# A change to a kernel

A Trainium2 kernel in Tile. Each change is traced through the code before it is run; then its result is given, and at the end why.

## The inputs

From the reference program:

~~~python
D_MODEL = 2048
BATCH = 1
SEQ = 256
DEPTH = 1
SB_HEADS = 16
SB_HEAD_DIM = 128
SB_BLOCK = 128
GDN_HEADS = 16
GDN_K_DIM = 128
GDN_V_DIM = 128
GDN_CONV = 4
GDN_CHUNK = 64
D_FF = -(-8 * D_MODEL // (3 * 256)) * 256
EPS = 1e-6
D_SB = SB_HEADS * SB_HEAD_DIM
D_GDN_K = GDN_HEADS * GDN_K_DIM
D_GDN_V = GDN_HEADS * GDN_V_DIM
D_GDN_QKV = 2 * D_GDN_K + D_GDN_V
IN_SPLITS = (D_SB, D_SB, D_SB, D_GDN_QKV, D_GDN_V, GDN_HEADS, GDN_HEADS, D_MODEL, D_MODEL)
IN_OFFSETS = tuple(int(o) for o in np.cumsum(IN_SPLITS)[:-1])
D_IN = int(sum(IN_SPLITS))
kernel_name = 'hybrid_stickbreak_gdn_adaln_block'
_drawn_inputs = setup_inputs
def setup_inputs(seed: int = 0) -> dict:
    key = jax.random.key(seed)
    ks = jax.random.split(key, 20)
    f32 = jnp.float32
    nrm = lambda k, shape, s: jax.random.normal(k, shape, f32) * s
    gain = lambda k, shape: 1.0 + 0.02 * jax.random.normal(k, shape, f32)
    dt = jnp.exp(jax.random.uniform(ks[10], (DEPTH, GDN_HEADS), f32, np.log(1e-3), np.log(1e-1)))
    return {
        'x': nrm(ks[0], (BATCH, SEQ, D_MODEL), 1.0),
        'c': nrm(ks[1], (BATCH, D_MODEL), 1.0),
        'w_mod': nrm(ks[2], (DEPTH, D_MODEL, 6 * D_MODEL), 0.5 * D_MODEL ** -0.5),
        'b_mod': nrm(ks[3], (DEPTH, 6 * D_MODEL), 0.02),
        'norm1_w': gain(ks[4], (DEPTH, D_MODEL)),
        'w_in': nrm(ks[5], (DEPTH, D_MODEL, D_IN), D_MODEL ** -0.5),
        'q_norm_w': gain(ks[6], (DEPTH, SB_HEAD_DIM)),
        'k_norm_w': gain(ks[7], (DEPTH, SB_HEAD_DIM)),
        'conv_w': nrm(ks[8], (DEPTH, GDN_CONV, D_GDN_QKV), GDN_CONV ** -0.5),
        'a_log': jnp.log(jax.random.uniform(ks[9], (DEPTH, GDN_HEADS), f32, 1.0, 16.0)),
        'dt_bias': dt + jnp.log(-jnp.expm1(-dt)),
        'o_norm_w': gain(ks[11], (DEPTH, GDN_V_DIM)),
        'p_a': nrm(ks[12], (DEPTH, D_SB, D_MODEL), D_SB ** -0.5),
        'p_b': nrm(ks[13], (DEPTH, D_GDN_V, D_MODEL), D_GDN_V ** -0.5),
        'w_out': nrm(ks[14], (DEPTH, D_MODEL, D_MODEL), D_MODEL ** -0.5),
        'norm2_w': gain(ks[15], (DEPTH, D_MODEL)),
        'w_gate': nrm(ks[16], (DEPTH, D_MODEL, D_FF), D_MODEL ** -0.5),
        'w_up': nrm(ks[17], (DEPTH, D_MODEL, D_FF), D_MODEL ** -0.5),
        'w_down': nrm(ks[18], (DEPTH, D_FF, D_MODEL), D_FF ** -0.5),
    }
def setup_inputs(seed=0):
    import zlib
    import numpy as np
    out = dict(_drawn_inputs(seed))
    spreads = {}
    factors = {'b_mod': 2.701,
     'norm1_w': 8.0,
     'q_norm_w': 22.054,
     'k_norm_w': 21.933,
     'a_log': 2.87,
     'o_norm_w': 8.0,
     'norm2_w': 8.0}
    for name, (base, spread) in spreads.items():
        noise = np.random.default_rng([zlib.crc32(name.encode()), seed]).standard_normal(out[name].shape)
        drawn = base * np.exp(spread * noise) if base else spread * noise
        out[name] = __import__('jax').numpy.asarray(drawn.astype(out[name].dtype))
    for name, factor in factors.items():
        out[name] = (out[name] * factor).astype(out[name].dtype)
    return out
~~~

## The kernel

This version passes the check below. Parts that the changes do not touch are left out, as marked.

~~~python
from collections import deque
from contextlib import ExitStack
import numpy as np
import concourse.bass as bass
import concourse.tile as tile
from concourse import mybir
F32 = mybir.dt.float32
F32R = mybir.dt.float32r
AF = mybir.ActivationFunctionType
ALU = mybir.AluOpType
AX = mybir.AxisListType
PSUM = bass.MemoryType.PSUM
P = 128
D = 2048
T = 256
NB = T // P
KT = D // P
H = 16
HG = 4
NG = H // HG
# ... lines 21 to 30 stand in the diff
OFF_GQ, OFF_GK, OFF_GV = 6144, 8192, 10240
OFF_Z, OFF_BA, OFF_GA, OFF_GB = 12288, 14336, 14368, 16416
def shape_constants():
    r = np.arange(P)[:, None]
    c = np.arange(P)[None, :]
    q = np.arange(64)[None, :]
    cols = [
        (r == c),
        np.ones((P, P)),
        (r <= c),
        (r > c),
# ... lines 42 to 48 stand in the diff
class Job:
    def __init__(self, w, c0, act, done, kt=KT, chan=False, pump=2, hooks=None, before=None, tag="acc", kb=0):
        self.w, self.c0, self.act, self.done = w, c0, act, done
        self.kt, self.chan, self.pump = kt, chan, pump
        self.hooks = hooks or {}
        self.before = before
        self.tag, self.kb = tag, kb
def body(tc, cst, x, c, w_mod, b_mod, norm1_w, w_in, q_norm_w, k_norm_w, conv_w, a_log, dt_bias,
# ... lines 57 to 59 left out
    x, w_mod, b_mod, w_in, p_a, p_b, w_out, w_gate, w_up, w_down, out, conv_w = (
        t[0] for t in (x, w_mod, b_mod, w_in, p_a, p_b, w_out, w_gate, w_up, w_down, out, conv_w))
    xv = x.rearrange("(b p) d -> p b d", p=P)
    cp = ctx.enter_context(tc.tile_pool(name="cp", bufs=1))
    wp = ctx.enter_context(tc.tile_pool(name="wp", bufs=1))
    big = ctx.enter_context(tc.tile_pool(name="big", bufs=6))
    ps = ctx.enter_context(tc.tile_pool(name="ps", bufs=4, space=PSUM))
    def bank(name, tag="ms"):
        return ps.tile([P, 512], F32, tag=tag, name=name)
    def s16(name, dt=F32):
        return big.tile([P, 16, T], dt, tag="s16", name=name)
    def mm(o, lhsT, rhs, start=True, stop=True):
        nc.tensor.matmul(o, lhsT=lhsT, rhs=rhs, start=start, stop=stop, skip_group_check=True)
    def tt(o, a, b, op):
        nc.vector.tensor_tensor(out=o, in0=a, in1=b, op=op)
    def stt(o, a, s, b, op0, op1, **kw):
        nc.vector.scalar_tensor_tensor(out=o, in0=a, scalar=s, in1=b, op0=op0, op1=op1, **kw)
    def act(o, i, f, **kw):
        nc.scalar.activation(out=o, in_=i, func=f, **kw)
    def f32(t):
        return t.bitcast(F32)
    cs = cp.tile([P, 8 * P + 64 * len(LEVELS)], F32, name="cs")
    nc.sync.dma_start(out=cs, in_=cst)
    ident, ones, triU, triL, negtriL, negones, maskS, m1 = (cs[:, i * P:(i + 1) * P] for i in range(8))
    xmask = [cs[:, 8 * P + 64 * i:8 * P + 64 * (i + 1)] for i in range(len(LEVELS))]
    rmask = cp.tile([P, 4, P], F32R, name="rmask")
# ... lines 86 to 91 stand in the diff
    crow = cp.tile([96, 2, P], F32, name="crow")
    nc.gpsimd.memset(rows, 0.0)
    nc.sync.dma_start(out=rows[32:48], in_=c.rearrange("o (k p) -> (o k) p", p=P))
    nc.sync.dma_start(out=rows[0:16], in_=norm1_w.rearrange("o (k p) -> (o k) p", p=P))
# ... lines 96 to 101 left out
    pb = bank("pb_cols")
    tr(pb[:, 0:P], rows)
# ... lines 104 to 106 left out
    qkw = cp.tile([P, 2], F32, name="qkw")
    nc.vector.tensor_scalar(out=qkw[:, 0:1], in0=cols[:, 48:49], scalar1=ISD, scalar2=None, op0=ALU.mult)
    nc.vector.tensor_copy(out=qkw[:, 1:2], in_=cols[:, 49:50])
    half = cp.tile([P, 16], F32, name="half")
    nc.gpsimd.memset(half, -0.5)
    def rsqrt(o, i):
        nc.gpsimd.tensor_tensor(out=o, in0=i, in1=half[:, 0:o.shape[-1]], op=ALU.pow)
    def mod_steps(i, acc, tag, width, bufs):
        v0 = i * D
        nc.gpsimd.memset(acc, 0.0)
        nc.sync.dma_start(out=acc[0:1], in_=b_mod[v0:v0 + D].rearrange("(o d) -> o d", o=1))
        parts = [(k, j) for k in range(KT) for j in range(0, D, width)]
        tiles = {}
        def load(n):
            k, j = parts[n]
            t = wp.tile([P, width], F32, tag=tag, name=f"wm{i}_{n}", bufs=bufs)
# ... lines 123 to 125 left out
        for n, (k, j) in enumerate(parts):
            if n + 1 < len(parts):
                load(n + 1)
            t = tiles.pop(n)
            stt(acc[:, j:j + width], t, cc[:, k:k + 1], acc[:, j:j + width], ALU.mult, ALU.add)
            yield
    def mod_cols(acc, o):
        for j in range(2):
            b = bank("pb_mod")
            for i in range(8):
                k = 8 * j + i
                mm(b[:, i * 64:(i + 1) * 64], acc[:, k * P:(k + 1) * P], ones[:, 0:64])
            nc.vector.tensor_copy(out=o[:, 8 * j:8 * j + 8], in_=b[:, 0:512:64])
            yield
    def mod_bcast(acc, o, pool):
        for j in range(4):
            sl = slice(j * 512, (j + 1) * 512)
            hi = pool.tile([P, 512], F32R, tag="c2", name="bch", bufs=4)
            lo = pool.tile([P, 512], F32R, tag="c2", name="bcl", bufs=4)
            nc.scalar.copy(out=hi, in_=acc[:, sl])
            tt(lo, acc[:, sl], f32(hi), ALU.subtract)
            yield
            b = bank("pb_bc")
            mm(b, onesr, hi, True, False)
            mm(b, onesr, lo, False, True)
            nc.scalar.copy(out=o[:, sl], in_=b)
            yield
    chains = deque()
    tph = {}
    credit = [0.0]
    def pump(n):
        credit[0] = min(credit[0] + n, 3.0) if n < 100 else n
        n = int(credit[0])
        credit[0] -= n
        while n > 0 and chains:
            try:
                next(chains[0])
                n -= 1
            except StopIteration:
                chains.popleft()
    def drain():
        while chains:
            pump(1000)
    background = deque()
    def pump_bg(n=1):
        while n > 0 and background and "tp" in tph:
            try:
                next(background[0])
# ... lines 174 to 179 stand in the diff
        steps += [(j, q) for j in jobs for q in range(j.kt // 2)]
        ns = len(steps)
        raws, splits = {}, {}
        def load(n):
            j, q = steps[n]
            r = wp.tile([P, 2, 512], F32, tag="raw", name="raw", bufs=RAWS)
            nc.sync.dma_start(out=r, in_=j.w[j.kb * P + q * 256:j.kb * P + (q + 1) * 256, j.c0:j.c0 + 512].rearrange("(k p) n -> p k n", p=P))
            raws[n] = r
        def split(n):
            r = raws.pop(n)
            wh = wp.tile([P, 2, 512], F32R, tag="wh", name="wh", bufs=3)
            wl = wp.tile([P, 2, 512], F32R, tag="wl", name="wl", bufs=3)
            nc.scalar.copy(out=wh, in_=r)
            tt(wl, r, f32(wh), ALU.subtract)
# ... lines 194 to 206 stand in the diff
                j.acc = [bank("acc", j.tag) for _ in range(2)]
            wh, wl = splits.pop(n)
            acc = j.acc
            for kk in range(2):
                k = q * 2 + kk
                if k in j.hooks:
                    j.hooks[k]()
                ah, al = j.act()
                ka = j.kb + k
                first, last = k == 0, k == j.kt - 1
                if j.chan:
                    for cb in range(4):
                        o = acc[cb // 2][:, (cb % 2) * T:(cb % 2 + 1) * T]
                        s = slice(cb * P, (cb + 1) * P)
                        mm(o, wh[:, kk, s], ah[:, ka], first and cb % 2 == 0, False)
                        mm(o, wh[:, kk, s], al[:, ka], False, False)
                        mm(o, wl[:, kk, s], ah[:, ka], False, last)
                else:
                    for b in range(NB):
                        s = slice(b * P, (b + 1) * P)
                        mm(acc[b], ah[:, ka, s], wh[:, kk], first, False)
                        mm(acc[b], al[:, ka, s], wh[:, kk], False, False)
                        mm(acc[b], ah[:, ka, s], wl[:, kk], False, last)
                if n < n_outer and sums:
# ... lines 231 to 233 left out
                pump(j.pump)
# ... lines 235 to 237 left out
            if q == j.kt // 2 - 1:
                j.done(acc)
    tps_cm = tc.tile_pool(name="tps", bufs=1, reuse_waits="tile")
    tps = tps_cm.__enter__()
    acc01 = big.tile([P, 2, D], F32, tag="s16", name="acc01")
    accb = big.tile([P, 2, D], F32, tag="s16", name="accb")
    nc.gpsimd.memset(acc01, 0.0)
    nc.sync.dma_start(out=acc01[0:1, 0], in_=b_mod[D:2 * D].rearrange("(o d) -> o d", o=1))
# ... lines 246 to 248 left out
    def u_sums(pi):
        k0, kn = pieces[pi]
        c0, cn = k0 * P, kn * P
# ... lines 252 to 276 left out
    for _ in range(8):
        next(sums[0])
    xs = big.tile([P, NB, D], F32, tag="s16", name="xs")
# ... lines 280 to 302 left out
    for j in range(KT // 2):
        pt = bank("pb_u")
# ... lines 305 to 308 left out
        nc.scalar.copy(out=xT[:, 2 * j:2 * j + 2], in_=pt.rearrange("p (a t) -> p a t", t=T))
    wbah = tps.tile([P, KT, 32], F32R, name="wbah")
    wbal = tps.tile([P, KT, 32], F32R, name="wbal")
    nc.scalar.copy(out=wbah, in_=wba)
    tt(wbal, wba, f32(wbah), ALU.subtract)
    uh, ul = s16("uh", F32R), s16("ul", F32R)
    uact = lambda: (uh, ul)
    pba = []
    def u_piece(pi):
        k0, kn = pieces[pi]
        for _ in sums.pop():
# ... lines 320 to 336 left out
    beta = cp.tile([P, NB, H], F32, name="beta")
    gt = cp.tile([P, NB, H], F32, name="gt")
    gth = cp.tile([P, NB, H], F32R, name="gth")
    gtl = cp.tile([P, NB, H], F32R, name="gtl")
    egc = cp.tile([P, NB, H], F32, name="egc")
    edec = cp.tile([P, H], F32, name="edec")
    def gdn_scalars():
        baT = cp.tile([32, T], F32, name="baT")
        nc.vector.tensor_copy(out=baT, in_=pba[0][0:32, 0:T])
        pt = bank("pb_ba2")
# ... lines 347 to 353 left out
        act(gs[:, 0], ba[:, :, 0:16], AF.Exp, scale=-1.0)
        nc.vector.tensor_scalar(out=gs[:, 0], in0=gs[:, 0], scalar1=1.0, scalar2=None, op0=ALU.add)
        nc.vector.reciprocal(out=beta, in_=gs[:, 0])
        y = gs[:, 1]
        tt(y, ba[:, :, 16:32], adt[:, 1:2, :].to_broadcast([P, NB, H]), ALU.add)
        act(gs[:, 2], y, AF.Abs)
        act(gs[:, 2], gs[:, 2], AF.Exp, scale=-1.0)
        act(gs[:, 2], gs[:, 2], AF.Ln, bias=1.0)
        stt(gs[:, 3], y, 0.0, gs[:, 2], ALU.max, ALU.add)
        act(ea, adt[:, 0], AF.Exp)
        stt(gt, gs[:, 3], -1.0, ea.unsqueeze(1).to_broadcast([P, NB, H]), ALU.mult, ALU.mult)
        nc.scalar.copy(out=gth, in_=gt)
        tt(gtl, gt, f32(gth), ALU.subtract)
        pg = bank("pb_g")
        mm(pg[:, 0:32], triU, gt.rearrange("p a b -> p (a b)"))
        mm(pg[:, 32:48], triL, gt[:, 0])
        act(egc, pg[:, 0:32].rearrange("p (a b) -> p a b", b=H), AF.Exp)
        act(edec, pg[:, 32:48], AF.Exp)
    def bc(v, n=P):
        return v.unsqueeze(2).to_broadcast([P, v.shape[1], n])
    def mid(v, n):
        return v.unsqueeze(1).to_broadcast([P, n, v.shape[1]])
    def four(b):
        return b.rearrange("p (h n) -> p h n", h=4)
    def conv_done(dst, blk, part=None):
        def done(acc):
            if part is not None:
                for i in range(2):
                    tt(part[:, i], acc[i], part[:, i], ALU.add)
                acc = [part[:, i] for i in range(2)]
            for cb in range(4):
                ch = blk * 4 + cb
                src = acc[cb // 2][:, (cb % 2) * T:(cb % 2 + 1) * T]
                d = dst[:, cb]
                w = lambda tap: cwv[:, tap * 48 + ch:tap * 48 + ch + 1]
                act(d, src, AF.Copy, scale=w(3))
                for tap in (2, 1, 0):
                    s = 3 - tap
# ... lines 392 to 403 stand in the diff
        u0 = four(wB[:, 2, 512:1024])
        u0e = four(wB[:, 3, 0:512])
# ... lines 406 to 578 stand in the diff
        tph["tp"] = tph["cm"].__enter__()
        tph["obp"] = big.tile([P, NB, D], F32, tag="s16", name="obp")
        gdn_scalars()
    part = []
    def park(i):
        def done(acc):
            if not part:
                part.append(big.tile([P, 4, 2, 512], F32, tag="s16", name="part"))
            for n in range(2):
                nc.scalar.copy(out=part[0][:, i, n], in_=acc[n])
        return done
    jobs = []
    outer = ([], [])
    for g in range(NG):
        tl = {}
# ... lines 594 to 599 stand in the diff
            def done(acc, tl=tl, n=n, i=i, g=g, begin=begin):
                if g == 0 and n == "q":
                    open_phase()
# ... lines 603 to 609 stand in the diff
            piece_hook = lambda lo, hi: {k0: (lambda pi=pi: u_piece(pi)) for pi, (k0, _) in enumerate(pieces)
# ... lines 611 to 622 stand in the diff
            oa["h"], oa["l"] = s16("oah", F32R), s16("oal", F32R)
            tc.keep_in_program_order(nc.scalar.preload_act_table_set("natural_log_exp_and_others"))
        tp = tph["tp"]
# ... lines 626 to 654 stand in the diff
            mm(z[:, T:W3], kT[:, h, P:T], qT[:, h, P:T])
# ... lines 656 to 690 stand in the diff
            mm(po[:, P:T], vs[:, 1, hc], wt[:, T:W3], False, True)
# ... lines 692 to 701 stand in the diff
            def done(acc, tl=tl, n=n, g=g):
# ... lines 703 to 711 stand in the diff
        yield from mod_steps(i, acc, "mraw", 1024, 2)
        yield from mod_cols(acc, mcols[:, slot])
    background.append(mod_col_task(3, 3))
    background.append(mod_col_task(4, 2))
    st = {}
    def ga_begin():
        st["ga"] = big.tile([P, NB, D], F32, tag="s16", name="ga")
    def ga_done(n):
        def done(acc):
            for b in range(NB):
                act(st["ga"][:, b, n * 512:(n + 1) * 512], acc[b], AF.Sigmoid)
        return done
    for n in range(4):
        jobs.append(Job(w_in, OFF_GA + n * 512, uact, ga_done(n), pump=PUMP_S, before=ga_begin if n == 0 else None))
# ... lines 726 to 731 stand in the diff
    jobs = []
    def pa_done(n):
        def done(acc):
            for b in range(NB):
                d = st["ga"][:, b, n * 512:(n + 1) * 512]
                tt(d, acc[b], d, ALU.mult)
        return done
    for n in range(4):
        jobs.append(Job(p_a, n * 512, lambda: (oa["h"], oa["l"]), pa_done(n)))
    def split_out(o_h, o_l, pt, k0, b, scale=None):
        oh = o_h[:, k0:k0 + 4, b * P:(b + 1) * P]
        ol = o_l[:, k0:k0 + 4, b * P:(b + 1) * P]
        if scale is None:
            nc.scalar.copy(out=oh, in_=four(pt))
            tt(ol, four(pt), f32(oh), ALU.subtract)
        else:
            act(oh, four(pt), AF.Copy, scale=scale)
            stt(ol, four(pt), scale, f32(oh), ALU.mult, ALU.subtract)
    def transpose_chain(src, o_h, o_l, k0, scale=None):
        for b in range(NB):
            pt = bank("pb_tr")
            for i in range(4):
                tr(pt[:, i * P:(i + 1) * P], src(b)[:, i * P:(i + 1) * P])
            yield
            split_out(o_h, o_l, pt, k0, b, scale)
# ... lines 757 to 759 left out
    def z_done(n):
        def done(acc):
            for b in range(NB):
                zs = tq.tile([P, 512], F32, tag="c2", name="zs", bufs=4)
                act(zs, acc[b], AF.Silu)
                d = tph["obp"][:, b, n * 512:(n + 1) * 512]
                tt(d, d, zs, ALU.mult)
            chains.append(transpose_chain(lambda b: tph["obp"][:, b, n * 512:(n + 1) * 512], st["obh"], st["obl"], n * 4, onc))
        return done
# ... lines 769 to 772 left out
    def gb_done(n):
        def done(acc):
# ... lines 775 to 779 left out
    def pb_begin():
        drain()
        st["mh"], st["ml"] = s16("mh", F32R), s16("ml", F32R)
    def pb_done(n):
        def done(acc):
# ... lines 785 to 790 left out
    for n in range(4):
        jobs.append(Job(p_b, n * 512, lambda: (st["obh"], st["obl"]), pb_done(n), pump=1,
                        before=pb_begin if n == 0 else None))
    def gate_task(i, key):
        acc = tq.tile([P, D], F32, tag="macc2", name="macc2", bufs=1)
        yield from mod_steps(i, acc, "mraw", 1024, 2)
# ... lines 797 to 803 left out
    def wo_done(n):
        def done(acc):
            for b in range(NB):
                sl = slice(n * 512, (n + 1) * 512)
# ... lines 808 to 813 left out
    for n in range(4):
        jobs.append(Job(w_out, n * 512, lambda: (st["mh"], st["ml"]), wo_done(n), pump=1,
                        before=wo_begin if n == 0 else None, hooks={12: drain} if n == 0 else None))
# ... lines 817 to 824 left out
        hn = big.tile([P, NB, D], F32, tag="s16", name="hn")
# ... lines 826 to 832 left out
    def norm_apply(src, A, B, oh, ol):
        for j in range(KT // 2):
            pt = bank("pb_u")
# ... lines 836 to 850 left out
    for part, (f0, nf) in enumerate(((0, 6), (6, 5))):
# ... lines 852 to 854 left out
            fb = [big.tile([P, 4, 1024], F32R, tag="s16", name=f"ff{i}") for i in range(3)]
            st["fb"] = fb
        class FF:
# ... lines 858 to 862 left out
            def __getitem__(self, key):
                _, k, s = key
# ... lines 865 to 870 left out
        def g_done(f):
            def done(acc):
                st["sg"] = []
                for b in range(NB):
                    t = tq.tile([P, 512], F32, tag="sg", name="sg", bufs=4)
                    act(t, acc[b], AF.Silu)
                    st["sg"].append(t)
            return done
        def up_done(f):
            def done(acc):
# ... lines 881 to 884 left out
                chains.append(transpose_chain(lambda b: sg[b], fh, fl, f * 4))
            return done
        for f in range(nf):
            c0 = (f0 + f) * 512
            jobs.append(Job(w_gate, c0, u2act, g_done(f), pump=1, before=half_begin if f == 0 else None))
            jobs.append(Job(w_up, c0, u2act, up_done(f), pump=1))
# ... lines 891 to 893 left out
        def dn_done(n, part):
            def done(acc):
                sl = slice(n * 512, (n + 1) * 512)
                for b in range(NB):
                    t = tq.tile([P, 512], F32, tag="c2", name="dt", bufs=4)
                    tt(t, acc[b], st["g2"][:, sl], ALU.mult)
                    hd = st["h"][:, b, sl]
                    tt(hd, hd, t, ALU.add)
                    if part:
                        nc.sync.dma_start(out=out[b * P:(b + 1) * P, sl], in_=hd)
            return done
        for n in range(4):
            jobs.append(Job(w_down[f0 * 512:(f0 + nf) * 512], n * 512,
                            lambda: (FF(st["fb"], 0), FF(st["fb"], 1)), dn_done(n, part), kt=nf * 4, pump=1,
                            before=dn_begin if n == 0 else None, hooks={nf * 4 - 4: drain} if n == 0 else None))
# ... lines 909 to 914 stand in the diff
        'o_norm_w', 'p_a', 'p_b', 'w_out', 'norm2_w', 'w_gate', 'w_up', 'w_down']
def kernel(**inputs):
    import concourse.bacc as _bacc
    from concourse.bass_utils import run_bass_kernel_spmd as _run
# ... lines 919 to 921 left out
    for name, a in feed:
        arrays[f"in_{name}"] = a
        args.append(nc.dram_tensor(f"in_{name}", a.shape, mybir.dt.from_np(a.dtype), kind="ExternalInput").ap())
    o = nc.dram_tensor("out_0", (1, T, D), F32, kind="ExternalOutput").ap()
# ... lines 926 to 929 left out
~~~

## The check

Each version is built for the chip and then run in the instruction-level simulator with its race detector on. The run must end, and the outputs must be finite and agree with the reference within bounds. A version can fail by a data race, a semaphore race, a deadlock, NaN or inf, wrong values, a read of memory that it has not written, or a refusal by the build. The simulator fills memory that was never written with NaN and refuses most reads of bytes that still belong to an earlier tile. Tile gives a tile its slot at its first write; tiles of one tag take their slots in the order in which the code first writes them, while other ready work may be reordered; a deadlock over slots is found when the kernel is built. The race detector takes semaphore waits and drains, with what follows from them, as order. Queue order serves between TensorE's matmuls and transposes, except in the row-tile case below; on another engine it does not order a compute instruction's write after an earlier compute instruction's read, whatever the distance. It also counts as data races, when nothing orders them, two engines on one PSUM bank and 32-partition quadrant, reads included; two matmuls from different row tiles of one tiling mode into one bank and quadrant; and two Pool instructions in which different Q7 cores both read or both write the same 16 partitions, the cores being counted from each operand's start partition. A wait on an engine's compute instruction covers its earlier compute instructions. Most reads of SBUF or PSUM bytes last written under another tensor's name are refused, padding included.

## Change 1, to the kernel above

~~~diff
--- before.py
+++ after.py
@@ -21,10 +21,16 @@
 DFF = 5632
 EPS = 1e-6
 RAWS = 6
-PUMP_G = 1.5
-PUMP_G2 = 2.5
+PUMP_G2 = 1.4
+PUMP_GL = 1.1
+PUMP_S = 1.0
 BGF = 120
-PUMP_S = 2.0
+AHEAD = 2
+H2 = 5
+F_G = 1
+F_BV = 1
+ORD = 1
+ORD2 = 0
 LEVELS = (2, 4, 8, 16, 32)
 ISD = float(128 ** -0.5)
 OFF_SBQ, OFF_SBK, OFF_SBV = 0, 2048, 4096
@@ -42,7 +48,7 @@
         -1.0 * (r > c),
         -np.ones((P, P)),
         (r < c),
-        -1.0 * ((r % 2 == 1) & (c == r - 1)),
+        ((r % 2 == 1) & (c == r - 1)),
     ]
     cols += [((r // s) == 2 * (q // s)) for s in LEVELS]
     return np.ascontiguousarray(np.concatenate([np.asarray(m, np.float32) for m in cols], axis=1))
@@ -86,6 +92,7 @@
     for i, m in enumerate((triU, negtriL, negones, ones)):
         nc.scalar.copy(out=rmask[:, i], in_=m)
     triUr, negtriLr, negonesr, onesr = (rmask[:, i] for i in range(4))
+    xm = [m.bitcast(mybir.dt.uint32) for m in xmask]
     def tr(o, i):
         nc.tensor.transpose(o, i, ident)
     rows = cp.tile([P, P], F32, name="rows")
@@ -174,6 +181,15 @@
                 n -= 1
             except StopIteration:
                 background.popleft()
+    guard = []
+    def order():
+        if ORD:
+            g = tc.manual_schedule(engines={mybir.EngineType.PE})
+            g.__enter__()
+            guard.append(g)
+    def unorder():
+        while guard:
+            guard.pop().__exit__(None, None, None)
     def run_jobs(jobs, bg_every=0, outer=(), bg_from=0):
         steps = [(j, q) for group in outer for q in range(group[0].kt // 2) for j in group]
         n_outer = len(steps)
@@ -194,13 +210,16 @@
             splits[n] = (wh, wl)
         for n in range(min(RAWS - 1, ns)):
             load(n)
-        split(0)
+        for n in range(AHEAD):
+            split(n)
         tick = 0
         for n, (j, q) in enumerate(steps):
             if n + RAWS - 1 < ns:
                 load(n + RAWS - 1)
-            if n + 1 < ns:
-                split(n + 1)
+            if n == n_outer and (outer or ORD2):
+                order()
+            if n + AHEAD < ns:
+                split(n + AHEAD)
             if q == 0:
                 if j.before:
                     j.before()
@@ -392,12 +411,14 @@
                     stt(d[:, s:], src[:, :T - s], w(tap), d[:, s:], ALU.mult, ALU.add)
             act(dst, dst, AF.Silu)
         return done
+    GDN_ORDER = ("K0 D0 K1 KK0 D1 T0 V0 X0 KK1 Q0 T1 X0 V1 Q0 A0 X0 X1 Q0 Q1 B0 X0 X1 A1 Q0 Q1 B1 X0 X1 . Q0 Q1 . "
+                 "Y0 X1 . W0 Q1 . U0 X1 . S0 Q1 . S1 Y1 O0 . W1 R1 . U1 . . O1 . E1").split()
     def gdn_chain(g, qT, kT, vT):
         hs = slice(g * HG, (g + 1) * HG)
         wA, wB = (big.tile([P, 4, 1024], F32, tag="s16", name=f"gw{i}") for i in range(2))
         sysv = lambda t: t.rearrange("p (s n) -> p s n", n=P)
         bv, L, Dm, attT = (sysv(wA[:, i]) for i in range(4))
-        U, Tm, att = (sysv(wB[:, i]) for i in range(3))
+        U, Tm = (sysv(wB[:, i]) for i in range(2))
         tp = tph["tp"]
         obp = tph["obp"]
         X = wB[:, 2, 0:512].rearrange("p (s n) -> p s n", n=64)
@@ -406,173 +427,194 @@
         k0 = four(wB[:, 3, 512:1024])
         rr = tp.tile([P, 2, 16], F32, tag="rr", name="rr", bufs=2)
         r = rr[:, 1]
-        sqj = tp.tile([P, 512], F32, tag="h2", name="sqj", bufs=4)
-        for i, src in enumerate((kT, qT)):
-            for cch in range(NB):
-                ts = slice(cch * P, (cch + 1) * P)
-                b = bank("pb_k")
-                for h in range(HG):
-                    tr(b[:, h * P:(h + 1) * P], src[:, h, ts])
-                if i == 0 and cch == 0:
-                    nc.scalar.copy(out=k0, in_=four(b))
-                for h in range(HG):
-                    n = (1 - i) * 8 + cch * HG + h
-                    act(sqj[:, h * P:(h + 1) * P], b[:, h * P:(h + 1) * P], AF.Square, accum_out=rr[:, 0, n:n + 1])
-                yield
-            n8 = slice((1 - i) * 8, (1 - i) * 8 + 8)
-            nc.vector.tensor_scalar(out=rr[:, 0, n8], in0=rr[:, 0, n8], scalar1=EPS, scalar2=None, op0=ALU.add)
-            rsqrt(r[:, n8], rr[:, 0, n8])
-            yield
-            if i == 0:
-                rk = r[:, 8:16]
-                two = lambda v: v.rearrange("p (c h) -> p c h", c=NB)
-                co = tp.tile([P, 3, 8], F32, tag="co", name="co", bufs=2)
-                tt(two(co[:, 0]), beta[:, :, hs], two(rk), ALU.mult)
-                tt(co[:, 1], co[:, 0], rk, ALU.mult)
-                tt(co[:, 2, 0:4], co[:, 1, 4:8], egc[:, 1, hs], ALU.mult)
-                brk, brk2, bge = co[:, 0], co[:, 1], co[:, 2, 0:4]
-                yield
-        for cch in range(NB):
-            ts = slice(cch * P, (cch + 1) * P)
-            s4 = slice(cch * HG, (cch + 1) * HG)
-            b = bank("pb_v")
-            for h in range(HG):
-                tr(b[:, h * P:(h + 1) * P], vT[:, h, ts])
-            tt(bv[:, s4], four(b), bc(brk[:, s4]), ALU.mult)
-            yield
-            Gh, Gl = (four(tp.tile([P, 512], F32R, tag="h2", name=f"G{i}", bufs=4)) for i in range(2))
-            tt(Gh, mid(triL, HG), bc(f32(gth)[:, cch, hs]), ALU.mult)
-            tt(Gl, mid(triL, HG), bc(f32(gtl)[:, cch, hs]), ALU.mult)
-            yield
-            b = bank("pb_d")
-            mm(b, triUr, Gh, True, False)
-            mm(b, triUr, Gl, False, True)
-            act(Dm[:, s4], four(b), AF.Exp)
-            yield
-        for cch in range(NB):
-            ts = slice(cch * P, (cch + 1) * P)
-            s4 = slice(cch * HG, (cch + 1) * HG)
-            b = bank("pb_kk")
-            for h in range(HG):
-                s = cch * HG + h
-                mm(b[:, h * P:(h + 1) * P], kT[:, h, ts], kT[:, h, ts])
-            for h in range(HG):
-                s = cch * HG + h
-                stt(L[:, s], b[:, h * P:(h + 1) * P], brk2[:, s:s + 1], Dm[:, s], ALU.mult, ALU.mult)
-            yield
-            b = bank("pb_qk")
-            for h in range(HG):
-                mm(b[:, h * P:(h + 1) * P], qT[:, h, ts], kT[:, h, ts])
-            tt(att[:, s4], four(b), Dm[:, s4], ALU.mult)
-            yield
-            b = bank("pb_at")
-            for h in range(HG):
-                tr(b[:, h * P:(h + 1) * P], att[:, cch * HG + h])
-            tt(attT[:, s4], four(b), mid(triU, HG), ALU.mult)
-            yield
+        rq, rk = r[:, 0:8], r[:, 8:16]
+        co = tp.tile([P, 3, 8], F32, tag="co", name="co", bufs=2)
+        brk, nbrk2, bge = co[:, 0], co[:, 1], co[:, 2, 0:4]
+        sso = tp.tile([P, 4, 8], F32, tag="sso", name="sso", bufs=2)
         flat = lambda t: t.rearrange("p s n -> p (s n)")
-        tt(Tm, L, mid(m1, 8), ALU.mult)
-        yield
-        tt(Tm, Tm, mid(ident, 8), ALU.add)
-        yield
-        nc.vector.transpose(out=flat(U), in_=flat(Tm))
-        yield
-        for li, s in enumerate(LEVELS):
-            odd = U.rearrange("p y (b t s) -> p y b t s", t=2, s=s)[:, :, :, 1, :]
-            b = bank("pb_x")
-            for y_ in range(8):
-                mm(b[:, y_ * 64:(y_ + 1) * 64].rearrange("p (b s) -> p b s", s=s), L[:, y_], odd[:, y_])
-                if y_ == 3:
-                    yield
-            tt(X, b.rearrange("p (y n) -> p y n", n=64), mid(xmask[li], 8), ALU.mult)
-            yield
-            b = bank("pb_q")
-            for y_ in range(8):
-                mm(b[:, y_ * 64:(y_ + 1) * 64], Tm[:, y_], X[:, y_])
-                if y_ == 3:
-                    yield
-            tt(odd, odd, b.rearrange("p (y b s) -> p y b s", y=8, s=s), ALU.subtract)
-            yield
-            if s < 32:
-                nc.vector.transpose(out=flat(Tm), in_=flat(U))
-                yield
+        h2 = lambda n, dt=F32: four(tp.tile([P, 512], dt, tag="h2", name=n, bufs=H2))
+        level = [0, 0]
         H64 = slice(0, 64)
         L64 = slice(64, 128)
-        b = bank("pb_t")
-        for y_ in range(8):
-            nc.tensor.transpose(b[H64, y_ * 64:(y_ + 1) * 64], U[H64, y_, H64], ident[H64, H64])
-        nc.scalar.copy(out=Tm[H64, :, H64], in_=b[H64].rearrange("p (y n) -> p y n", n=64))
+        hold = {}
+        def gates(c):
+            Gh, Gl = h2("Gh", F32R), h2("Gl", F32R)
+            for h in range(HG):
+                hh = g * HG + h
+                if F_G:
+                    act(Gh[:, h], triL, AF.Copy, scale=f32(gth)[:, c, hh:hh + 1])
+                    act(Gl[:, h], triL, AF.Copy, scale=f32(gtl)[:, c, hh:hh + 1])
+            if not F_G:
+                tt(Gh, mid(triL, HG), bc(f32(gth)[:, c, hs]), ALU.mult)
+                tt(Gl, mid(triL, HG), bc(f32(gtl)[:, c, hs]), ALU.mult)
+            hold["G", c] = Gh, Gl
+        def step(op, c):
+            ts = slice(c * P, (c + 1) * P)
+            s4 = slice(c * HG, (c + 1) * HG)
+            sys = range(c * HG, (c + 1) * HG)
+            lo4 = slice(c * 256, (c + 1) * 256)
+            ph = lambda b, h: b[:, h * P:(h + 1) * P]
+            if op in "KT":
+                src, n0 = (kT, 8) if op == "K" else (qT, 0)
+                b = bank("pb_" + op)
+                for h in range(HG):
+                    tr(ph(b, h), src[:, h, ts])
+                if op == "K" and c == 0:
+                    nc.scalar.copy(out=k0, in_=four(b))
+                j = h2("sqj")
+                for h in range(HG):
+                    n = n0 + c * HG + h
+                    act(j[:, h], ph(b, h), AF.Square, accum_out=rr[:, 0, n:n + 1])
+                n4 = slice(n0 + c * HG, n0 + (c + 1) * HG)
+                nc.vector.tensor_scalar(out=rr[:, 0, n4], in0=rr[:, 0, n4], scalar1=EPS, scalar2=None, op0=ALU.add)
+                rsqrt(r[:, n4], rr[:, 0, n4])
+                if op == "K":
+                    tt(brk[:, s4], beta[:, c, hs], rk[:, s4], ALU.mult)
+                    stt(nbrk2[:, s4], brk[:, s4], -1.0, rk[:, s4], ALU.mult, ALU.mult)
+                    if c:
+                        tt(bge, nbrk2[:, 4:8], egc[:, 1, hs], ALU.mult)
+            elif op == "D":
+                Gh, Gl = hold.pop(("G", c))
+                b = bank("pb_d")
+                mm(b, triUr, Gh, True, False)
+                mm(b, triUr, Gl, False, True)
+                act(Dm[:, s4], four(b), AF.Exp)
+                if c == 0:
+                    gates(1)
+            elif op == "V":
+                b = bank("pb_v")
+                for h in range(HG):
+                    tr(ph(b, h), vT[:, h, ts])
+                if F_BV:
+                    for h in range(HG):
+                        act(bv[:, c * HG + h], ph(b, h), AF.Copy, scale=brk[:, c * HG + h:c * HG + h + 1])
+                else:
+                    tt(bv[:, s4], four(b), bc(brk[:, s4]), ALU.mult)
+            elif op == "KK":
+                b = bank("pb_kk")
+                for h in range(HG):
+                    mm(ph(b, h), kT[:, h, ts], kT[:, h, ts])
+                for h, s in enumerate(sys):
+                    stt(L[:, s], ph(b, h), nbrk2[:, s:s + 1], Dm[:, s], ALU.mult, ALU.mult)
+                te, to = Tm[:, s4, 0:P:2], Tm[:, s4, 1:P:2]
+                tt(te, L[:, s4, 0:P:2], mid(m1[:, 0:P:2], 4), ALU.mult)
+                nc.scalar.copy(out=to, in_=mid(ident[:, 1:P:2], 4))
+                tt(te, te, mid(ident[:, 0:P:2], 4), ALU.add)
+                nc.vector.transpose(out=flat(U[:, s4]), in_=flat(Tm[:, s4]))
+            elif op == "A":
+                att = (u0e, u0)[c]
+                b = bank("pb_qk")
+                for h in range(HG):
+                    mm(ph(b, h), qT[:, h, ts], kT[:, h, ts])
+                tt(att, four(b), Dm[:, s4], ALU.mult)
+            elif op == "B":
+                att = (u0e, u0)[c]
+                b = bank("pb_at")
+                for h in range(HG):
+                    tr(ph(b, h), att[:, h])
+                tt(attT[:, s4], four(b), mid(triU, HG), ALU.mult)
+            elif op in "XQ":
+                li = level[c]
+                s = LEVELS[li]
+                odd = U[:, s4].rearrange("p y (b t s) -> p y b t s", t=2, s=s)[:, :, :, 1, :]
+                b = bank("pb_" + op)[:, 0:256]
+                if op == "X":
+                    for h, y in enumerate(sys):
+                        mm(b[:, h * 64:(h + 1) * 64].rearrange("p (b s) -> p b s", s=s), L[:, y], odd[:, h])
+                    nc.scalar.copy(out=X[:, s4], in_=b.rearrange("p (y n) -> p y n", n=64))
+                else:
+                    for h, y in enumerate(sys):
+                        mm(b[:, h * 64:(h + 1) * 64], Tm[:, y], X[:, y])
+                    nc.vector.copy_predicated(out=odd, mask=xm[li].rearrange("p (b s) -> p b s", s=s).unsqueeze(1)
+                                              .to_broadcast([P, 4, 64 // s, s]),
+                                              data=b.rearrange("p (y b s) -> p y b s", y=4, s=s))
+                    if s < 32:
+                        nc.vector.transpose(out=flat(Tm[:, s4]), in_=flat(U[:, s4]))
+                    level[c] += 1
+            elif op == "Y":
+                b = bank("pb_X")
+                for h, y in enumerate(sys):
+                    mm(b[H64, h * 64:(h + 1) * 64], L[L64, y, H64], U[L64, y, L64])
+                nc.scalar.copy(out=X[H64, s4], in_=b[H64, 0:256].rearrange("p (y n) -> p y n", n=64))
+                b = bank("pb_t")
+                for h, y in enumerate(sys):
+                    nc.tensor.transpose(b[H64, h * 64:(h + 1) * 64], U[H64, y, H64], ident[H64, H64])
+                nc.vector.tensor_copy(out=Tm[H64, s4, H64], in_=b[H64, 0:256].rearrange("p (y n) -> p y n", n=64))
+            elif op == "W":
+                b = bank("pb_Q")
+                for h, y in enumerate(sys):
+                    mm(b[H64, h * 64:(h + 1) * 64], Tm[H64, y, H64], X[H64, y])
+                nc.scalar.copy(out=U[H64, s4, L64], in_=b[H64, 0:256].rearrange("p (y n) -> p y n", n=64))
+            elif (op, c) == ("U", 0):
+                b = bank("pb_u0")
+                for h in range(HG):
+                    mm(ph(b, h), U[:, h], bv[:, h])
+                tt(u0e, four(b), bc(edec[:, hs]), ALU.mult)
+                nc.scalar.copy(out=u0, in_=four(b))
+            elif (op, c) == ("S", 0):
+                b = bank("pb_s")
+                for h in range(HG):
+                    mm(ph(b, h), k0[:, h], u0e[:, h])
+                hold["S"] = S = h2("S")
+                nc.scalar.copy(out=S, in_=four(b))
+            elif (op, c) == ("O", 0):
+                b = bank("pb_o0")
+                for h in range(HG):
+                    mm(ph(b, h), attT[:, h], u0[:, h])
+                j = h2("sqj")
+                for h in range(HG):
+                    act(j[:, h], ph(b, h), AF.Square, accum_out=sso[:, 0, h:h + 1])
+                nc.scalar.copy(out=obp[:, 0, g * 512:(g + 1) * 512], in_=b)
+            elif (op, c) == ("S", 1):
+                b = bank("pb_ks")
+                for h in range(HG):
+                    mm(ph(b, h), kT[:, h, P:], hold["S"][:, h])
+                t1 = h2("t1")
+                tt(t1, four(b), bc(bge), ALU.mult)
+                tt(bv[:, HG:], bv[:, HG:], t1, ALU.add)
+            elif op == "R":
+                b = bank("pb_qs")
+                for h in range(HG):
+                    mm(ph(b, h), qT[:, h, P:], hold["S"][:, h])
+                hold["o"] = o1 = h2("o1")
+                tt(o1, four(b), bc(egc[:, 1, hs]), ALU.mult)
+            elif (op, c) == ("U", 1):
+                b = bank("pb_u1")
+                for h in range(HG):
+                    mm(ph(b, h), U[:, HG + h], bv[:, HG + h])
+                hold["u1"] = u1 = h2("u1")
+                nc.scalar.copy(out=u1, in_=four(b))
+            elif (op, c) == ("O", 1):
+                b = bank("pb_o1")
+                for h in range(HG):
+                    mm(ph(b, h), attT[:, HG + h], hold["u1"][:, h])
+                o1 = hold["o"]
+                tt(o1, four(b), o1, ALU.add)
+                j = h2("sqj")
+                for h in range(HG):
+                    act(j[:, h], o1[:, h], AF.Square, accum_out=sso[:, 0, HG + h:HG + h + 1])
+            elif op == "E":
+                tt(sso[:, 1], sso[:, 0], rq, ALU.mult)
+                tt(sso[:, 1], sso[:, 1], rq, ALU.mult)
+                nc.vector.tensor_scalar(out=sso[:, 1], in0=sso[:, 1], scalar1=1.0 / (128 * 128), scalar2=EPS,
+                                        op0=ALU.mult, op1=ALU.add)
+                rsqrt(sso[:, 2], sso[:, 1])
+                stt(sso[:, 3], sso[:, 2], ISD, rq, ALU.mult, ALU.mult)
+                dst0, dst1 = (obp[:, i, g * 512:(g + 1) * 512] for i in range(2))
+                o1 = hold["o"]
+                for h in range(HG):
+                    sl = slice(h * P, (h + 1) * P)
+                    act(dst0[:, sl], dst0[:, sl], AF.Copy, scale=sso[:, 3, h:h + 1])
+                    act(dst1[:, sl], o1[:, h], AF.Copy, scale=sso[:, 3, HG + h:HG + h + 1])
+            else:
+                raise ValueError(op)
+        gates(0)
         yield
-        b = bank("pb_x")
-        for y_ in range(8):
-            mm(b[H64, y_ * 64:(y_ + 1) * 64], L[L64, y_, H64], U[L64, y_, L64])
-        nc.vector.tensor_copy(out=X[H64], in_=b[H64].rearrange("p (y n) -> p y n", n=64))
         yield
-        b = bank("pb_q")
-        for y_ in range(8):
-            mm(b[H64, y_ * 64:(y_ + 1) * 64], Tm[H64, y_, H64], X[H64, y_])
-        nc.vector.tensor_scalar(out=U[H64, :, L64], in0=b[H64].rearrange("p (y n) -> p y n", n=64), scalar1=-1.0,
-                                scalar2=None, op0=ALU.mult)
-        yield
-        b = bank("pb_u0")
-        for h in range(HG):
-            mm(b[:, h * P:(h + 1) * P], U[:, h], bv[:, h])
-        nc.scalar.copy(out=u0, in_=four(b))
-        tt(u0e, four(b), bc(edec[:, hs]), ALU.mult)
-        yield
-        b = bank("pb_s")
-        for h in range(HG):
-            mm(b[:, h * P:(h + 1) * P], k0[:, h], u0e[:, h])
-        S = four(tp.tile([P, 512], F32, tag="h2", name="S", bufs=4))
-        nc.scalar.copy(out=S, in_=four(b))
-        yield
-        bo0 = bank("pb_o0")
-        for h in range(HG):
-            mm(bo0[:, h * P:(h + 1) * P], attT[:, h], u0[:, h])
-        sso = tp.tile([P, 4, 8], F32, tag="sso", name="sso", bufs=2)
-        sqj = tp.tile([P, 512], F32, tag="h2", name="sqj", bufs=4)
-        for h in range(HG):
-            act(sqj[:, h * P:(h + 1) * P], bo0[:, h * P:(h + 1) * P], AF.Square, accum_out=sso[:, 0, h:h + 1])
-        dst0 = obp[:, 0, g * 512:(g + 1) * 512]
-        nc.scalar.copy(out=dst0, in_=bo0)
-        yield
-        b = bank("pb_ks")
-        for h in range(HG):
-            mm(b[:, h * P:(h + 1) * P], kT[:, h, P:], S[:, h])
-        t1 = four(tp.tile([P, 512], F32, tag="h2", name="t1", bufs=4))
-        tt(t1, four(b), bc(bge), ALU.mult)
-        tt(bv[:, HG:], bv[:, HG:], t1, ALU.subtract)
-        yield
-        b = bank("pb_qs")
-        for h in range(HG):
-            mm(b[:, h * P:(h + 1) * P], qT[:, h, P:], S[:, h])
-        o1 = four(tp.tile([P, 512], F32, tag="h2", name="o1", bufs=4))
-        tt(o1, four(b), bc(egc[:, 1, hs]), ALU.mult)
-        yield
-        b = bank("pb_u1")
-        for h in range(HG):
-            mm(b[:, h * P:(h + 1) * P], U[:, HG + h], bv[:, HG + h])
-        u1 = four(tp.tile([P, 512], F32, tag="h2", name="u1", bufs=4))
-        nc.scalar.copy(out=u1, in_=four(b))
-        yield
-        b = bank("pb_o1")
-        for h in range(HG):
-            mm(b[:, h * P:(h + 1) * P], attT[:, HG + h], u1[:, h])
-        tt(o1, four(b), o1, ALU.add)
-        sqj = tp.tile([P, 512], F32, tag="h2", name="sqj", bufs=4)
-        for h in range(HG):
-            act(sqj[:, h * P:(h + 1) * P], o1[:, h], AF.Square, accum_out=sso[:, 0, HG + h:HG + h + 1])
-        yield
-        rq = r[:, 0:8]
-        tt(sso[:, 1], sso[:, 0], rq, ALU.mult)
-        tt(sso[:, 1], sso[:, 1], rq, ALU.mult)
-        nc.vector.tensor_scalar(out=sso[:, 1], in0=sso[:, 1], scalar1=1.0 / (128 * 128), scalar2=EPS, op0=ALU.mult, op1=ALU.add)
-        rsqrt(sso[:, 2], sso[:, 1])
-        stt(sso[:, 3], sso[:, 2], ISD, rq, ALU.mult, ALU.mult)
-        yield
-        tt(four(dst0), four(dst0), bc(sso[:, 3, 0:4]), ALU.mult)
-        tt(four(obp[:, 1, g * 512:(g + 1) * 512]), o1, bc(sso[:, 3, 4:8]), ALU.mult)
-        yield
+        for o in GDN_ORDER:
+            if o != ".":
+                step(o[:-1], int(o[-1]))
+            yield
     def open_phase():
         tps_cm.__exit__(None, None, None)
         tph["cm"] = tc.tile_pool(name="tpa", bufs=1, reuse_waits="tile")
@@ -594,6 +636,8 @@
         def begin(tl=tl):
             if "tp" not in tph:
                 return
+            while len(chains) > 1:
+                pump(1)
             for i, n in enumerate("qkv"):
                 tl[n] = tph["tp"].tile([P, HG, T], F32, tag=f"t4{i}", name=f"g{n}", bufs=2)
         for i, n in enumerate("qkv"):
@@ -603,7 +647,6 @@
                     begin()
                 conv_done(tl[n], i * 4 + g, part[0][:, i] if g == 1 else None)(acc)
                 if n == "v":
-                    drain()
                     chains.append(gdn_chain(g, tl["q"], tl["k"], tl["v"]))
             c0 = (OFF_GQ, OFF_GK, OFF_GV)[i] + g * 512
             tag = "ms" if n == "v" else "acc"
@@ -611,12 +654,12 @@
                                          if n == "q" and lo <= k0 < hi}
             bf = begin if i == 0 else None
             if g == 0:
-                outer[1].append(Job(w_in, c0, uact, done, chan=True, pump=PUMP_G, before=bf, tag=tag, hooks=piece_hook(8, 16)))
+                outer[1].append(Job(w_in, c0, uact, done, chan=True, pump=0, before=bf, tag=tag, hooks=piece_hook(8, 16)))
             elif g == 1:
-                outer[0].append(Job(w_in, c0, uact, park(i), kt=8, chan=True, pump=PUMP_G, tag=tag, hooks=piece_hook(0, 8)))
+                outer[0].append(Job(w_in, c0, uact, park(i), kt=8, chan=True, pump=0, tag=tag, hooks=piece_hook(0, 8)))
                 jobs.append(Job(w_in, c0, uact, done, kt=8, kb=8, chan=True, pump=PUMP_G2, before=bf))
             else:
-                jobs.append(Job(w_in, c0, uact, done, chan=True, pump=PUMP_G, before=bf))
+                jobs.append(Job(w_in, c0, uact, done, chan=True, pump=PUMP_G2 if g == 2 else PUMP_GL, before=bf))
     oa = {}
     def sb_chain(g, qs, ks, vs):
         if g == 0:
@@ -626,29 +669,38 @@
         w = big.tile([P, 4, 1024], F32, tag="s16", name="sbw")
         qT, kT = (w[:, i].rearrange("p (h t) -> p h t", h=HG) for i in range(2))
         rest = w[:, 2:4].rearrange("p a b -> p (a b)")
-        s8 = tp.tile([P, 2, 16], F32, tag="s8", name="s8", bufs=2)
-        sqj = tp.tile([P, 512], F32, tag="h2", name="sqj", bufs=4)
+        s8 = tp.tile([P, 2, 16], F32, tag="rr", name="s8", bufs=2)
+        h2 = lambda n, dt=F32: tp.tile([P, 512], dt, tag="h2", name=n, bufs=H2)
         for i, t in enumerate((qs, ks)):
             for b in range(NB):
+                j = h2("sqj")
                 for h in range(HG):
                     n = i * 8 + b * HG + h
-                    act(sqj[:, h * P:(h + 1) * P], t[:, b, h * P:(h + 1) * P], AF.Square, accum_out=s8[:, 0, n:n + 1])
-                yield
+                    act(j[:, h * P:(h + 1) * P], t[:, b, h * P:(h + 1) * P], AF.Square, accum_out=s8[:, 0, n:n + 1])
+            yield
         nc.vector.tensor_scalar(out=s8[:, 0], in0=s8[:, 0], scalar1=1.0 / P, scalar2=EPS, op0=ALU.mult, op1=ALU.add)
         rsqrt(s8[:, 1], s8[:, 0])
         yield
-        for i, (t, o) in enumerate(((qs, qT), (ks, kT))):
-            for b in range(NB):
-                n = i * 8 + b * HG
-                tt(four(t[:, b]), four(t[:, b]), bc(s8[:, 1, n:n + HG]), ALU.mult)
-                yield
-                pt = bank("pb_sq")
-                for h in range(HG):
-                    tr(pt[:, h * P:(h + 1) * P], t[:, b, h * P:(h + 1) * P])
-                act(o[:, :, b * P:(b + 1) * P], four(pt), AF.Copy, scale=qkw[:, i:i + 1])
-                yield
+        def scale(i, b):
+            t = (qs, ks)[i]
+            n = i * 8 + b * HG
+            tt(four(t[:, b]), four(t[:, b]), bc(s8[:, 1, n:n + HG]), ALU.mult)
+        order = ((0, 0), (1, 0), (0, 1), (1, 1))
+        scale(*order[0])
+        yield
+        for n, (i, b) in enumerate(order):
+            if n < 3:
+                scale(*order[n + 1])
+            yield
+            t, o = ((qs, qT), (ks, kT))[i]
+            pt = bank("pb_sq")
+            for h in range(HG):
+                tr(pt[:, h * P:(h + 1) * P], t[:, b, h * P:(h + 1) * P])
+            act(o[:, :, b * P:(b + 1) * P], four(pt), AF.Copy, scale=qkw[:, i:i + 1])
+            yield
         W3 = T + P
-        for h in range(HG):
+        hold = {}
+        def logits(h):
             par = h % 2
             z = bank("pb_z")
             mm(z[:, 0:T], kT[:, h, 0:P], qT[:, h, :])
@@ -656,35 +708,34 @@
             zz = z[:, 0:W3]
             SP = rest[:, par * W3:(par + 1) * W3]
             ls = rest[:, (2 + par) * W3:(3 + par) * W3]
-            a = tp.tile([P, 512], F32, tag="h2", name="a", bufs=4)[:, 0:W3]
+            a = h2("a")[:, 0:W3]
             act(a, zz, AF.Abs)
-            yield
             act(a, a, AF.Exp, scale=-1.0)
             act(a, a, AF.Ln, bias=1.0)
-            yield
             stt(SP, zz, 0.0, a, ALU.max, ALU.add)
             dsp = SP.rearrange("p (b t) -> p b t", b=3)[:, 0:3:2, :]
             tt(dsp, dsp, mid(maskS, 2), ALU.mult)
-            yield
             stt(ls, zz, 0.0, a, ALU.min, ALU.subtract)
-            SPh = tp.tile([P, 512], F32R, tag="h2", name="SPh", bufs=4)[:, 0:W3]
-            SPl = tp.tile([P, 512], F32R, tag="h2", name="SPl", bufs=4)[:, 0:W3]
+            SPh = h2("SPh", F32R)[:, 0:W3]
+            SPl = h2("SPl", F32R)[:, 0:W3]
             nc.scalar.copy(out=SPh, in_=SP)
             tt(SPl, SP, f32(SPh), ALU.subtract)
-            yield
+            hold["s", h] = SPh, SPl, ls
+        def after(h):
+            SPh, SPl, ls = hold.pop(("s", h))
             pa_ = bank("pb_af")
             mm(pa_[:, 0:W3], negtriLr, SPh, True, False)
             mm(pa_[:, 0:W3], negtriLr, SPl, False, False)
             mm(pa_[:, P:T], negonesr, SPh[:, T:W3], False, False)
             mm(pa_[:, P:T], negonesr, SPl[:, T:W3], False, True)
-            yield
-            wt = tp.tile([P, 512], F32, tag="h2", name="wt", bufs=4)[:, 0:W3]
+            wt = h2("wt")[:, 0:W3]
             tt(wt, pa_[:, 0:W3], ls, ALU.add)
-            yield
             act(wt, wt, AF.Exp)
             dw = wt.rearrange("p (b t) -> p b t", b=3)[:, 0:3:2, :]
             tt(dw, dw, mid(maskS, 2), ALU.mult)
-            yield
+            hold["w", h] = wt
+        def values(h):
+            wt = hold.pop(("w", h))
             po = bank("pb_oa")
             hc = slice(h * P, (h + 1) * P)
             mm(po[:, 0:T], vs[:, 0, hc], wt[:, 0:T], True, False)
@@ -692,10 +743,17 @@
             hh = g * HG + h
             nc.scalar.copy(out=oa["h"][:, hh], in_=po[:, 0:T])
             tt(oa["l"][:, hh], po[:, 0:T], f32(oa["h"][:, hh]), ALU.subtract)
-            yield
+        for n in range(HG + 1):
+            for f, h, gap in ((logits, n, 3), (values, n - 1, 2), (after, n, 2)):
+                if 0 <= h < HG:
+                    f(h)
+                    for _ in range(gap):
+                        yield
     for g in range(NG):
         tl = {}
         def begin(tl=tl):
+            while len(chains) > 1:
+                pump(1)
             for i, n in enumerate("qkv"):
                 tl[n] = tph["tp"].tile([P, NB, 512], F32, tag=f"t4{i}", name=f"s{n}", bufs=2)
         for i, n in enumerate("qkv"):
@@ -703,9 +761,8 @@
                 for b in range(NB):
                     nc.scalar.copy(out=tl[n][:, b], in_=acc[b])
                 if n == "v":
-                    drain()
                     chains.append(sb_chain(g, tl["q"], tl["k"], tl["v"]))
-            jobs.append(Job(w_in, (OFF_SBQ, OFF_SBK, OFF_SBV)[i] + g * 512, uact, done, pump=PUMP_S if g else PUMP_G,
+            jobs.append(Job(w_in, (OFF_SBQ, OFF_SBK, OFF_SBV)[i] + g * 512, uact, done, pump=PUMP_S if g else PUMP_GL,
                             before=begin if i == 0 else None))
     def mod_col_task(i, slot):
         acc = tph["tp"].tile([P, D], F32, tag="macc", name="macc", bufs=1)
@@ -726,6 +783,7 @@
     run_jobs(jobs, bg_every=4, outer=outer, bg_from=BGF)
     drain()
     pump_bg(1000)
+    unorder()
     tph["cm"].__exit__(None, None, None)
     tpc = tc.tile_pool(name="tpc", bufs=1, reuse_waits="tile")
     tq = tpc.__enter__()
@@ -909,6 +967,7 @@
     run_jobs(jobs, bg_every=6)
     drain()
     pump_bg(1000)
+    unorder()
     tpc.__exit__(None, None, None)
     ctx.close()
 _INS = ['x', 'c', 'w_mod', 'b_mod', 'norm1_w', 'w_in', 'q_norm_w', 'k_norm_w', 'conv_w', 'a_log', 'dt_bias',
~~~

### Trace

1. The diff in order, what each hunk touches.
 - Constants: pump rates fall (`PUMP_S` 2.0 to 1.0), `AHEAD = 2`, `H2 = 5`, `ORD = 1`, `ORD2 = 0`.
 - `m1` changes sign; `xm` views the level masks as uint32.
 - `order()`/`unorder()` open and close `tc.manual_schedule` on PE; `run_jobs` opens it at `n == n_outer` and splits two steps ahead (tags `wh`, `wl`).
 - `gdn_chain` is rewritten as ordered steps over `wA`, `wB`, `h2`, `rr`, `co`, `sso` and the `ms` banks.
 - `drain()` leaves the two `done` functions; `begin` pumps while `len(chains) > 1`.
 - `sb_chain` is reordered, with `s8` on tag `rr`.
 - `unorder()` follows both final drains.

2. Sign algebra. L is now scaled by `nbrk2`, so `L*m1` equals the old product. `m1` is nonzero only at even columns, so `to` needs just `ident`. `bge` comes from `nbrk2`, and `bv` now adds `t1`. W copies without negation because L carries the sign. All four agree with the old arithmetic.

3. Does masking after Q, rather than before, change values? At level s, U is block diagonal in blocks of s, starting at 2. `Tm.T @ X` is then U times X, keeping row blocks apart, so masking rows of X or of the product gives the same entries. The target entries of `odd` are zero beforehand, so `copy_predicated` equals the old subtraction with the sign flipped. The data is the one PSUM input, the mask is SBUF, and all start at partition 0; ones as uint32 are nonzero. The Trainium skill's VectorE page prints CopyPredicated's start-partition rule, which holds here.

4. GDN_ORDER by hand. X0 and Q0 each occur five times, alternating, before Y0; X1 and Q1 likewise before Y1. D0 calls `gates(1)` before D1 pops it. V, KK and A follow K and D of their half. `att` sits in `u0e`/`u0`: A0 to B0 and A1 to B1 finish before U0 rewrites them. X has its own 512 columns. S0 precedes S1 and R1; R1 and U1 precede O1. U, Tm, X and L are written per half before being read. No unwritten read appears.

5. Buffers of the loop. At step n, split n+2 leaves `wh` live for n, n+1, n+2: three slots, `bufs=3`. Raw tiles live are n+2 to n+5 after the split, inside six. In `sb_chain`, `wt` of head n plus `a`, `SPh`, `SPl` of head n+1 is four of five `h2` slots. The `t4` tags have two slots, and `begin` leaves at most one older chain unemitted. These close.

6. The `s16` pool has six slots. GDN phase: `uh`, `ul`, `part`, `obp`, `gw0`, `gw1` make six, and the next chain's `gw` tiles start after the previous chain is wholly emitted. SB phase: `uh`, `ul`, `obp`, `oah`, `oal`, `sbw` make six again. Then `ga` comes seventh. `uh`/`ul` are read until the fourth `ga` job, `obp` until the z jobs, `oah`/`oal` until `p_a`. So `ga` can only take the slot of the last `sbw`.

7. How much of the last SB chain is emitted by then? `pump(j.pump)` stands inside the `kk` loop, so a 16-k job pumps 16 times. SB group three ends with `chains.append(sb_chain(...))`, its predecessor having had 48 pumps for 40 yields. `ga` jobs pump at `PUMP_S = 1.0`; an empty deque saves no credit, since `credit[0] -= n` runs regardless. Job 0 gives 16 steps, job 1 another 16: 32 (33 at most from a rounded fraction).

8. The chain's yields: 2 squares, 1 rsqrt, 1 scale, 8 transposes make 12. Then logits(0) 13 to 15, after(0) 16 to 17, logits(1) 18 to 20, values(0) 21 to 22, after(1) 23 to 24, logits(2) 25 to 27, values(1) 28 to 29, after(2) 30 to 31, logits(3) 32 to 34, values(2) 35 to 36, after(3) 37 to 38, values(3) 39 to 40. The last reader of `sbw` is `tt(wt, pa_[:, 0:W3], ls, ALU.add)` in after(3), because `ls` lies in `rest`. It is emitted at step 37, inside `ga` job 2, and needs that step's `pb_af` matmuls.

9. Does job 2 need the slot earlier? `bank("acc", j.tag)` has `bufs=4`, two per job. Job 0 holds two, job 1 two, so job 2's first matmul waits for job 0's banks. Those are released by `act(st["ga"]...)` of job 0, whose first write needs the `ga` slot. `sbw` of chain 3 was first written during steps 5 to 12, before `ga`, so the order of first writes does not help.

10. The circle: job 2's first matmul waits for an `acc` bank; the bank waits for the sigmoid into `ga`; `ga` waits for `sbw`; `sbw` waits for the after(3) matmuls, written later on PE. Without a fixed PE order the scheduler could bring those matmuls forward. `order()` opened at step 36, when the outer jobs ended, and `unorder()` comes only after `drain()`, so PE is held to written order across these jobs. Before the change 32 steps per job at `PUMP_S = 2.0` emitted the whole chain during job 1, and PE was free.

11. Do unprinted lines break it? Lines 235 to 237 sit beside the pump and the printed names suggest background work; `ga_begin` only makes the tile. The background chains use the phase pool, not `s16`. Nothing printed drains before job 2.

12. Weighing: the algebra, step order and smaller pools close. The seventh `s16` tile under a fixed PE order forms a cycle by count, met when the build assigns slots. The one uncertain link is the exact meaning of `manual_schedule`. The forecast is a deadlock over the slot of `ga`.

Verdict before the run: it deadlocks (chance of passing: 34 in 100).

### Result

The version deadlocked.

~~~text
DeadlockException: Deadlock detected!
Tile wm2_2_8769 (needed by I-8770, InstDMACopy from kernel.py::130) is waiting for a slot of tag 'mraw' of pool 'wp' (bufs=2); all of that tag's slots are held by wm2_0_8710, wm2_1_8712.
Tile ga_7885 (needed by I-8111, InstActivation from kernel.py::84) is waiting for a slot of tag 's16' of pool 'big' (bufs=6); all of that tag's slots are held by oah_5919, oal_5920, obp_1678, sbw_7894, uh_209, ul_210.
Tile acc_8337 (needed by I-8339, InstMatmult from kernel.py::78) is waiting for a slot of tag 'acc' (without tag= or offset=, a tile's tag is its name) of pool 'ps' (bufs=4); all of that tag's slots are held by acc_7886, acc_7887, acc_8119, acc_8120.
Tile wh_8353 (needed by I-8355, InstTensorCopy from kernel.py::208) is waiting for a slot of tag 'wh' (without tag= or offset=, a tile's tag is its name) of pool 'wp' (bufs=3); all of that tag's slots are held by wh_8272, wh_8299, wh_8333.
Tile raw_8424 (needed by I-8425, InstDMACopy from kernel.py::202) is waiting for a slot of tag 'raw' (without tag= or offset=, a tile's tag is its name) of pool 'wp' (bufs=6); all of that tag's slots are held by raw_8270, raw_8297, raw_8331, raw_8351, raw_8374, raw_8401.
If the tiles on a line above must be live at the same time, raise bufs= for their tag or give some of them another tag.
  line 985, in kernel: with tile.TileContext(nc) as tc:
~~~

## Trying a fix

Steps 8 to 10 found it: acc_8337 waits for the banks of acc_7886 and acc_7887, their sigmoid for ga_7885, ga_7885 for sbw_7894, whose last reader needs the `pb_af` matmuls of after(3), which follow acc_8337's first matmuls in the fixed PE order. The chain must be emitted before job 2's matmuls.

~~~diff
--- before.py
+++ after.py
@@ -780,5 +780,6 @@
         return done
     for n in range(4):
-        jobs.append(Job(w_in, OFF_GA + n * 512, uact, ga_done(n), pump=PUMP_S, before=ga_begin if n == 0 else None))
+        jobs.append(Job(w_in, OFF_GA + n * 512, uact, ga_done(n), pump=PUMP_S,
+                        before=ga_begin if n == 0 else drain if n == 2 else None))
     run_jobs(jobs, bg_every=4, outer=outer, bg_from=BGF)
     drain()
~~~

With `drain` as the `before` of `ga` job 2, steps 33 to 40 of the last chain precede that job's matmuls on PE. They need only `ms` banks and `h2` slots, four of five, so `sbw` ends, `ga` gets its slot and the `acc` banks come free. No tile is added, and later job runs leave PE unordered. The remaining risk is a race or wrong values in the rewritten chains, which the deadlock kept from being run. Chance of passing: 80 in 100.

The patched version passed the check.

The check passed, so the circle over the `ga` slot is gone in the build; the patched version was not run on a chip. The patch cures the fault for the check: the last chain's remaining matmuls now stand before `ga` job 2's on PE. It gives up the interleaving of those steps with that job's matmuls. The try's "must" asks for more than the circle needs: the last read of `sbw` is in after(3), at step 37, so emitting the chain up to that step would free the slot. `PUMP_S = 1.0` and the PE order stay, and no second place needed mending.

## Why change 1 failed

The waits for slots come from the message and the written order from the code; that `manual_schedule` holds PE to that order is read from its use, since no message states it. The deciding rule: a tile that waits for a slot of its tag holds back its first writer, and a matmul held in written order on PE cannot pass an earlier one that waits for that writer. Before the change, `PUMP_S = 2.0` emitted the chain before job 2, and PE was not held to written order.

On a chip. The build stops while the instructions are being ordered, so no program exists and nothing reaches a chip.

The trace in hindsight. Steps 6 to 10 decided it: the `s16` count, the pumps before job 2, the place of the last `sbw` read, and PE held in order. The message confirms the six holders and the four `acc` banks, and the pass of the patched version confirms that emitting the chain before job 2 is enough.

Step 5 counts one raw tile too many: `split(n + 2)` pops raw n+2, so n+2 to n+5 are live before the split and n+3 to n+5 after it; the conclusion stands. Its four `h2` slots are right. Step 6 probably ends the reads of `uh`/`ul` too early, since the z and second-gate columns of `w_in` likely belong to later jobs whose lines are left out; this would only keep those slots held longer.

Step 10 rested on a guess about `manual_schedule`, which the result supports. Step 11 rested on left-out lines; its doubt is settled, since none of them prevented the deadlock. Its claim that the background chains use the phase pool is incomplete: `mod_steps` also takes `mraw` tiles from `wp`, though none from `s16`.

To carry over. Where PE's order is fixed and a background chain is pumped between foreground jobs, count how much of the chain is emitted before the foreground jobs exhaust their PSUM banks, and check whether a tile those jobs evacuate into waits for a slot that the unemitted part must release.
